# Mixture-of-experts stage: condition for the second expert pass, rank table used by each pass, and placement of the gate computation

A Trainium2 kernel in raw Bass, reviewed for correctness before it was run.

## The reference

~~~python
import jax, jax.numpy as jnp
from jax import lax
import numpy as np
D_MODEL = 1024
BATCH = 1
SEQ = 256
DEPTH = 2
ROPE_THETA = 10000.0
Q_BLOCK = 128
NORM_EPS = 1e-6
SUBLN_EPS = 1e-5
DA_HEAD_DIM = 64
DA_V_DIM = 2 * DA_HEAD_DIM
DA_WIDTH = D_MODEL // 2
DA_HEADS = DA_WIDTH // DA_V_DIM
MLA_V_DIM = 128
MLA_WIDTH = D_MODEL - DA_WIDTH
MLA_HEADS = MLA_WIDTH // MLA_V_DIM
MLA_Q_RANK = D_MODEL // 4
MLA_KV_RANK = D_MODEL // 8
MLA_NOPE_DIM = 64
MLA_ROPE_DIM = 32
MLA_QK_DIM = MLA_NOPE_DIM + MLA_ROPE_DIM
MIX_WIDTH = DA_WIDTH + MLA_WIDTH
IN_SIZES = (
    DA_HEADS * 2 * DA_HEAD_DIM,
    DA_HEADS * 2 * DA_HEAD_DIM,
    DA_HEADS * DA_V_DIM,
    MLA_Q_RANK,
    MLA_KV_RANK,
    MLA_ROPE_DIM,
)
IN_COLS = sum(IN_SIZES)
IN_SPLITS = [int(v) for v in np.cumsum(IN_SIZES)[:-1]]
FF_DENSE = 2816
N_EXPERTS = 8
TOP_K = 2
FF_EXPERT = (7 * D_MODEL) // 2
N_DENSE = (DEPTH + 1) // 2
N_MOE = DEPTH // 2
kernel_name = "hybrid_diffattn_mla_moe_encoder"
def rmsnorm(x, g, eps=NORM_EPS):
    xf = x.astype(jnp.float32)
    y = xf * lax.rsqrt(jnp.mean(xf * xf, axis=-1, keepdims=True) + eps)
    return (y * g.astype(jnp.float32)).astype(x.dtype)
def rope_tables(positions, dim):
    inv = 1.0 / (ROPE_THETA ** (jnp.arange(0, dim, 2, dtype=jnp.float32) / dim))
    ang = positions.astype(jnp.float32)[..., None] * inv
    return jnp.cos(ang), jnp.sin(ang)
def apply_rope(x, cos, sin):
    extra = x.ndim - 3
    shp = cos.shape[:2] + (1,) * extra + cos.shape[-1:]
    c, s = cos.reshape(shp), sin.reshape(shp)
    xf = x.astype(jnp.float32)
    half = x.shape[-1] // 2
    x1, x2 = xf[..., :half], xf[..., half:]
    return jnp.concatenate([x1 * c - x2 * s, x1 * s + x2 * c], axis=-1).astype(x.dtype)
def map_query_blocks(fn, q):
    b, s = q.shape[:2]
    nb = s // Q_BLOCK
    qb = jnp.moveaxis(q.reshape((b, nb, Q_BLOCK) + q.shape[2:]), 1, 0)
    out = lax.map(fn, qb)
    out = jnp.moveaxis(out, 0, 1)
    return out.reshape((b, s) + out.shape[3:])
def diff_attention(q, k, v, lam):
    scale = DA_HEAD_DIM ** -0.5
    kf = k.astype(jnp.float32)
    vf = v.astype(jnp.float32)
    def block(qb):
        s = jnp.einsum('bqhcd,bkhcd->bhcqk', qb.astype(jnp.float32), kf) * scale
        p = jax.nn.softmax(s, axis=-1)
        w = p[:, :, 0] - lam * p[:, :, 1]
        return jnp.einsum('bhqk,bkhd->bqhd', w, vf)
    return map_query_blocks(block, q)
def softmax_attention(q, k, v, scale):
    kf = k.astype(jnp.float32)
    vf = v.astype(jnp.float32)
    def block(qb):
        s = jnp.einsum('bqhd,bkhd->bhqk', qb.astype(jnp.float32), kf) * scale
        p = jax.nn.softmax(s, axis=-1)
        return jnp.einsum('bhqk,bkhd->bqhd', p, vf)
    return map_query_blocks(block, q)
def swiglu(h, w_gate, w_up, w_down):
    return (jax.nn.silu(h @ w_gate) * (h @ w_up)) @ w_down
def moe_swiglu(h, router, w_gate, w_up, w_down):
    b, s, d = h.shape
    t = h.reshape(b * s, d)
    logits = (t @ router).astype(jnp.float32)
    top_v, top_i = lax.top_k(logits, TOP_K)
    gates = jax.nn.softmax(top_v, axis=-1)
    combine = jnp.sum(jax.nn.one_hot(top_i, N_EXPERTS, dtype=jnp.float32)
                      * gates[..., None], axis=1)
    y = jnp.zeros((b * s, d), jnp.float32)
    for e in range(N_EXPERTS):
        ye = swiglu(t, w_gate[e], w_up[e], w_down[e]).astype(jnp.float32)
        y = y + combine[:, e:e + 1] * ye
    return y.reshape(b, s, d).astype(h.dtype)
def setup_inputs(seed: int = 0) -> dict:
    key = jax.random.key(seed)
    ks = jax.random.split(key, 24)
    f32 = jnp.float32
    def nrm(k, shape, fan_in):
        return jax.random.normal(k, shape, f32) * (fan_in ** -0.5)
    def gain(k, shape):
        return 1.0 + 0.01 * jax.random.normal(k, shape, f32)
    return {
        "x": jax.random.normal(ks[0], (BATCH, SEQ, D_MODEL), f32),
        "positions": jnp.tile(jnp.arange(SEQ, dtype=jnp.int32)[None, :], (BATCH, 1)),
        "w_in": nrm(ks[1], (DEPTH, D_MODEL, IN_COLS), D_MODEL),
        "w_out": nrm(ks[2], (DEPTH, MIX_WIDTH, D_MODEL), MIX_WIDTH),
        "norm_mix": gain(ks[3], (DEPTH, D_MODEL)),
        "norm_ffn": gain(ks[4], (DEPTH, D_MODEL)),
        "da_lambda_q1": 0.1 * jax.random.normal(ks[5], (DEPTH, DA_HEAD_DIM), f32),
        "da_lambda_k1": 0.1 * jax.random.normal(ks[6], (DEPTH, DA_HEAD_DIM), f32),
        "da_lambda_q2": 0.1 * jax.random.normal(ks[7], (DEPTH, DA_HEAD_DIM), f32),
        "da_lambda_k2": 0.1 * jax.random.normal(ks[8], (DEPTH, DA_HEAD_DIM), f32),
        "da_subln": gain(ks[9], (DEPTH, DA_V_DIM)),
        "mla_q_norm": gain(ks[10], (DEPTH, MLA_Q_RANK)),
        "mla_w_uq": nrm(ks[11], (DEPTH, MLA_Q_RANK, MLA_HEADS * MLA_QK_DIM), MLA_Q_RANK),
        "mla_kv_norm": gain(ks[12], (DEPTH, MLA_KV_RANK)),
        "mla_w_ukv": nrm(ks[13], (DEPTH, MLA_KV_RANK, MLA_HEADS * (MLA_NOPE_DIM + MLA_V_DIM)), MLA_KV_RANK),
        "ffn_w_gate": nrm(ks[14], (N_DENSE, D_MODEL, FF_DENSE), D_MODEL),
        "ffn_w_up": nrm(ks[15], (N_DENSE, D_MODEL, FF_DENSE), D_MODEL),
        "ffn_w_down": nrm(ks[16], (N_DENSE, FF_DENSE, D_MODEL), FF_DENSE),
        "moe_router": nrm(ks[17], (N_MOE, D_MODEL, N_EXPERTS), D_MODEL),
        "moe_w_gate": nrm(ks[18], (N_MOE, N_EXPERTS, D_MODEL, FF_EXPERT), D_MODEL),
        "moe_w_up": nrm(ks[19], (N_MOE, N_EXPERTS, D_MODEL, FF_EXPERT), D_MODEL),
        "moe_w_down": nrm(ks[20], (N_MOE, N_EXPERTS, FF_EXPERT, D_MODEL), FF_EXPERT),
        "norm_final": gain(ks[21], (D_MODEL,)),
    }
def reference(x, positions, w_in, w_out, norm_mix, norm_ffn,
              da_lambda_q1, da_lambda_k1, da_lambda_q2, da_lambda_k2, da_subln,
              mla_q_norm, mla_w_uq, mla_kv_norm, mla_w_ukv,
              ffn_w_gate, ffn_w_up, ffn_w_down,
              moe_router, moe_w_gate, moe_w_up, moe_w_down, norm_final):
    b, s, _ = x.shape
    cos_da, sin_da = rope_tables(positions, DA_HEAD_DIM)
    cos_ml, sin_ml = rope_tables(positions, MLA_ROPE_DIM)
    for l in range(DEPTH):
        h = rmsnorm(x, norm_mix[l])
        proj = h @ w_in[l]
        da_q, da_k, da_v, c_q, c_kv, k_rope = jnp.split(proj, IN_SPLITS, axis=-1)
        da_q = apply_rope(da_q.reshape(b, s, DA_HEADS, 2, DA_HEAD_DIM), cos_da, sin_da)
        da_k = apply_rope(da_k.reshape(b, s, DA_HEADS, 2, DA_HEAD_DIM), cos_da, sin_da)
        da_v = da_v.reshape(b, s, DA_HEADS, DA_V_DIM)
        lambda_init = 0.8 - 0.6 * float(np.exp(-0.3 * l))
        lam = (jnp.exp(jnp.sum(da_lambda_q1[l].astype(jnp.float32) * da_lambda_k1[l].astype(jnp.float32)))
               - jnp.exp(jnp.sum(da_lambda_q2[l].astype(jnp.float32) * da_lambda_k2[l].astype(jnp.float32)))
               + lambda_init)
        o_da = diff_attention(da_q, da_k, da_v, lam)
        o_da = rmsnorm(o_da, da_subln[l], SUBLN_EPS) * (1.0 - lambda_init)
        o_da = o_da.reshape(b, s, DA_WIDTH).astype(x.dtype)
        q = (rmsnorm(c_q, mla_q_norm[l]) @ mla_w_uq[l]).reshape(b, s, MLA_HEADS, MLA_QK_DIM)
        q = jnp.concatenate([q[..., :MLA_NOPE_DIM],
                             apply_rope(q[..., MLA_NOPE_DIM:], cos_ml, sin_ml)], axis=-1)
        kv = (rmsnorm(c_kv, mla_kv_norm[l]) @ mla_w_ukv[l]).reshape(
            b, s, MLA_HEADS, MLA_NOPE_DIM + MLA_V_DIM)
        k_nope, v_ml = kv[..., :MLA_NOPE_DIM], kv[..., MLA_NOPE_DIM:]
        k_pe = apply_rope(k_rope[:, :, None, :], cos_ml, sin_ml)
        k = jnp.concatenate([k_nope, jnp.broadcast_to(k_pe, (b, s, MLA_HEADS, MLA_ROPE_DIM))], axis=-1)
        o_ml = softmax_attention(q, k, v_ml, MLA_QK_DIM ** -0.5)
        o_ml = o_ml.reshape(b, s, MLA_WIDTH).astype(x.dtype)
        x = x + jnp.concatenate([o_da, o_ml], axis=-1) @ w_out[l]
        h = rmsnorm(x, norm_ffn[l])
        if l % 2 == 0:
            i = l // 2
            x = x + swiglu(h, ffn_w_gate[i], ffn_w_up[i], ffn_w_down[i])
        else:
            i = l // 2
            x = x + moe_swiglu(h, moe_router[i], moe_w_gate[i], moe_w_up[i], moe_w_down[i])
    return rmsnorm(x, norm_final)
_drawn_inputs = setup_inputs
def setup_inputs(seed=0):
    import zlib
    import numpy as np
    out = dict(_drawn_inputs(seed))
    spreads = {}
    factors = {'norm_ffn': 6.272,
     'da_subln': 4.694,
     'mla_q_norm': 8.0,
     'mla_kv_norm': 8.0,
     'norm_final': 5.486}
    for name, (base, spread) in spreads.items():
        noise = np.random.default_rng([zlib.crc32(name.encode()), seed]).standard_normal(out[name].shape)
        drawn = base * np.exp(spread * noise) if base else spread * noise
        out[name] = __import__('jax').numpy.asarray(drawn.astype(out[name].dtype))
    for name, factor in factors.items():
        out[name] = (out[name] * factor).astype(out[name].dtype)
    return out
~~~

## The kernel before

This version passed the check below.

Parts that the change does not touch are left out, as marked.

~~~python
from contextlib import ExitStack
import numpy as np
import concourse.bass as bass
from concourse import mybir
P = 128
D = 1024
S = 256
TOKS = S // P
KC = D // P
DEPTH = 2
NORM_EPS, SUBLN_EPS = 1e-6, 1e-5
DA_HEADS, DA_DIM, DA_V = 4, 64, 128
DA_COLS = DA_HEADS * 2 * DA_DIM
HALF = DA_DIM // 2
ML_HEADS, NOPE, ROPE, ML_V = 4, 64, 32, 128
ML_QK = NOPE + ROPE
Q_RANK, KV_RANK = 256, 128
ML_Q_COLS = ML_HEADS * ML_QK
KV_HEAD = NOPE + ML_V
KV_COLS = ML_HEADS * KV_HEAD
REST = Q_RANK + KV_RANK + ROPE
IN_COLS = 3 * DA_COLS + REST
FREQS = HALF + ROPE // 2
FF_DENSE, FF_EXPERT = 2816, 3584
EXPERTS = 8
FB = 512
DENSE_STEPS = -(-FF_DENSE // FB)
DENSE_LAST = FF_DENSE - (DENSE_STEPS - 1) * FB
STEPS = FF_EXPERT // FB
UNIT = 1024
TILE_UNITS = 4
SLOTS = 3
RING = 6
AHEAD = 5
LAYER_UNITS = (4 + 2) * TILE_UNITS
DENSE_UNITS = 2 * TILE_UNITS * DENSE_STEPS + TILE_UNITS * (DENSE_STEPS - 1) + DENSE_LAST // P
DENSE_TILES = 3 * DENSE_STEPS
STEP_UNITS, STEP_TILES = 3 * TILE_UNITS, 3
EXPERT_UNITS, EXPERT_TILES = STEPS * STEP_UNITS, STEPS * STEP_TILES
LAYER_TILES = 6
UNIT0 = (0, LAYER_UNITS + DENSE_UNITS)
TILE0 = (0, LAYER_TILES + DENSE_TILES)
MOE_UNIT, MOE_TILE = UNIT0[1] + LAYER_UNITS, TILE0[1] + LAYER_TILES
DENSE_UNIT, DENSE_TILE = LAYER_UNITS, LAYER_TILES
SHORT_TILE = DENSE_TILE + DENSE_TILES - 1
SHORT_BY = TILE_UNITS - DENSE_LAST // P
assert STEP_UNITS % RING == 0 and STEP_TILES % SLOTS == 0
JOBS = 12
DA_JOBS = DA_HEADS * TOKS
TWO_PI = 2 * np.pi
_C1 = float(np.float32(np.round(TWO_PI * 2**7) / 2**7))
_C2 = float(np.float32(np.round((TWO_PI - _C1) * 2**19) / 2**19))
_C3 = float(np.float32(TWO_PI - _C1 - _C2))
PI_DOWN = 3.1415925
NORM_PARTS, HEAD_PARTS = 4, 2
LAYER_PARTS = 2 * NORM_PARTS + HEAD_PARTS
IN_TILES = ((3 * DA_COLS, REST), (0, DA_COLS), (DA_COLS, DA_COLS), (2 * DA_COLS, DA_COLS))
def parts_before(norm):
    return norm // 2 * LAYER_PARTS + norm % 2 * (NORM_PARTS + HEAD_PARTS)
def lambda_init(layer):
    return 0.8 - 0.6 * float(np.exp(-0.3 * layer))
def rope_freqs():
    f = [1.0 / (np.float32(10000.0) ** (np.arange(0, d, 2, dtype=np.float32) / np.float32(d))) for d in (DA_DIM, ROPE)]
    return np.concatenate(f).astype(np.float32)[None, :]
class Place:
    def __init__(self, unit, tile, e=None, fb=None):
        self.unit, self.tile, self.e, self.fb = unit, tile, e, fb
    def plus(self, units, tiles):
        return Place(self.unit + units, self.tile + tiles, self.e, self.fb)
    def _dyn(self, n, per_expert, per_step):
        for reg, per in ((self.e, per_expert), (self.fb, per_step)):
            if reg is not None:
                n = reg * per + n
        return n
# ... lines 75 to 82 left out
    def freed(self, j):
        t = self.tile + j - SLOTS
        short = SHORT_BY if t >= SHORT_TILE else 0
        return self._dyn(TILE_UNITS * (t + 1) - short, EXPERT_UNITS, STEP_UNITS)
def encoder(nc, x_in, positions, w_in, w_out, norm_mix, norm_ffn, lq1, lk1, lq2, lk2, da_subln, mla_q_norm, mla_w_uq,
# ... lines 88 to 90 left out
    ALU, ACT, AX = mybir.AluOpType, mybir.ActivationFunctionType, mybir.AxisListType
    with ExitStack() as ctx:
        def sb(name, shape, dt=F32):
            return ctx.enter_context(nc.sbuf_tensor(name, shape, dt))
        def sem(name):
            return ctx.enter_context(nc.semaphore(name))
# ... lines 97 to 112 left out
        ARENA = 13184
# ... lines 114 to 195 left out
        share = sb("share", [P, TOKS, EXPERTS + 1])
        rank = [sb(f"rank{i}", [P, TOKS, EXPERTS + 1]) for i in range(2)]
        most = sb("most", [P, 1])
        over = sb("over", [P, 1])
        over_i = sb("over_i", [P, 1], I32)
        pick = sb("pick", [P, TOKS, P], F32R)
        psum = ctx.enter_context(nc.psum_tensor("psum", [P, 8, 512], F32))
# ... lines 203 to 254 left out
        def cols_of(step, moe):
            return DENSE_LAST if not moe and step == DENSE_STEPS - 1 else FB
        block = ctx.enter_context(nc.Block())
        @block.sync
        def _(sp):
            def load(place, j, src, cols=FB):
                if place.tile + j >= SLOTS:
                    sp.wait_ge(lo_ready, place.freed(j))
                if src.ndim == 3:
                    dst = raw[place.slot(j)][:, :].rearrange("p (c n) -> p c n", c=KC)[:, :, 0:cols]
                else:
                    dst = raw[place.slot(j)][:, 0:cols]
                sp.dma_start(dst, src).then_inc(loaded[place.slot(j)], 16)
# ... lines 268 to 316 left out
            attention(1)
            def experts(unit0, tile0):
                with sp.Fori(0, EXPERTS) as e:
                    first = Place(unit0, tile0, e=e)
# ... lines 321 to 327 left out
                    load(Place(unit0 + 8 + STEP_UNITS * (STEPS - 1), tile0 + 2 + STEP_TILES * (STEPS - 1), e=e), 0,
                         mdown_v[e, STEPS - 1], FB // P * D)
            experts(MOE_UNIT, MOE_TILE)
            load_gain(4)
            sp.wait_ge(flag_ready, 1)
            some_over = sp.value_load(over_i[0:1, 0:1], min_val=0, max_val=1)
            with sp.If(some_over == 1):
                experts(MOE_UNIT + EXPERTS * EXPERT_UNITS, MOE_TILE + EXPERTS * EXPERT_TILES)
            for t in range(TOKS):
                sp.wait_ge(h_ready, parts_before(4) + 2 * (t + 1))
# ... lines 338 to 340 left out
        def _(pool):
# ... lines 342 to 347 left out
            pool.affine_select(out=ident[:, :], in_=ident[:, :], compare_op=ALU.not_equal, fill=1.0, base=0,
                               pattern=[[-1, P]], channel_multiplier=1).then_inc(consts, 1)
            pool.affine_select(out=before[:, :], in_=before[:, :], compare_op=ALU.is_gt, fill=0.0, base=0,
                               pattern=[[1, P]], channel_multiplier=-1).then_inc(consts, 1)
            pool.iota(slot_no[:, :], pattern=[[1, P]], base=0, channel_multiplier=0,
                      allow_small_or_imprecise_dtypes=True).then_inc(consts, 1)
            pool.iota(expert_no[:, :, :], pattern=[[0, TOKS], [1, EXPERTS]], base=-EXPERTS, channel_multiplier=0,
                      allow_small_or_imprecise_dtypes=True).then_inc(consts, 1)
            for tab in (mask, share, rank[0], rank[1]):
                pool.memset(tab[:, :, EXPERTS:EXPERTS + 1], 0.0).then_inc(consts, 1)
        CONSTS = 11
        @block.scalar
        def _(sc):
# ... lines 361 to 377 left out
            def norm(k):
                if k:
                    sc.wait_ge(x_added, {1: 2, 2: 3, 3: 5, 4: 6}[k])
                else:
                    sc.wait_ge(x_loaded[0], 16)
                chain(sc.activation(h[:, 0, :], x[:, 0, :], ACT.Square, scale=D ** -0.5, accum_out=mean_sq[:, 0:1]))
# ... lines 384 to 395 left out
            def attention(l):
# ... lines 397 to 437 left out
                for i in range(JOBS + 3):
# ... lines 439 to 450 left out
                    if 0 <= j < JOBS:
                        n = S if j < DA_JOBS else 2 * S
                        sc.wait_ge(probs_turned, base + j + 1)
                        if j >= 2:
# ... lines 455 to 522 left out
            sc.activation(rs["e"][:, :], rs["d"][:, :], ACT.Exp).then_inc(router_exp, 1)
            def experts(unit0, tile0, fb0, tok0, e0):
                def gather_hi(e):
                    for g in range(2):
                        sc.wait_ge(gathered, (e + e0) * 4 + g + 1)
                        sc.activation(g_hi[:, 4 * g:4 * g + 4, :], bank[3 + g][:, :].rearrange("p (c t) -> p c t", c=4),
                                      ACT.Copy).then_inc(g_hi_ready, 1)
# ... lines 530 to 533 left out
                def step0(e, place, units):
                    high(place, units)
                    silu_of(place, e * STEPS + (fb0 + 1), 1, FB)
                    sc.wait_ge(give_turned, e + (e0 + 1))
                    sc.activation(giveT[:, :, :], bank[2][:, 0:S].rearrange("p (t s) -> p t s", t=TOKS),
                                  ACT.Copy).then_inc(giveT_ready, 1)
                def steps(e, reg):
                    step = Place(unit0 + 8, tile0 + 2, e=reg)
                    if reg is None:
                        step = step.plus(e * EXPERT_UNITS, e * EXPERT_TILES)
                    high(step, range(0, 9))
# ... lines 545 to 559 left out
                first = Place(unit0, tile0)
                if e0:
                    high(first, range(AHEAD))
                gather_hi(0)
                step0(0, first, range(AHEAD, 8))
                with sc.Fori(0, EXPERTS - 1) as e:
# ... lines 566 to 571 left out
                    step0(e + 1, nxt, range(1, 8))
                tail = steps(EXPERTS - 1, None)
                high(tail, [3])
                y_out(tail.plus(4, 1))
            experts(MOE_UNIT, MOE_TILE, DENSE_STEPS, DENSE_STEPS * TOKS, 0)
            sc.wait_ge(flag_ready, 1)
            some_over = sc.value_load(over_i[0:1, 0:1], min_val=0, max_val=1)
            with sc.If(some_over == 1):
                experts(MOE_UNIT + EXPERTS * EXPERT_UNITS, MOE_TILE + EXPERTS * EXPERT_TILES,
                        DENSE_STEPS + EXPERTS * STEPS, DENSE_STEPS * TOKS + EXPERTS * STEPS, EXPERTS)
            norm(4)
        @block.vector
        def _(ve):
# ... lines 585 to 597 left out
            def norm(k):
# ... lines 599 to 609 left out
                for g in range(4):
                    t, half = (g % 2, g // 2) if k < 4 else (g // 2, g % 2)
                    part = slice(half * 512, (half + 1) * 512)
                    ve.scalar_tensor_tensor(out=h[:, t, part], in0=x[:, t, part], scalar=norm_r[:, t:t + 1],
                                            in1=gain[k % 2][:, part], op0=ALU.mult, op1=ALU.mult).then_inc(h_ready, 1)
            def turn(k, first_bank):
                for g in range(4):
                    ve.wait_ge(tT_hi, 4 * k + g + 1)
                    t, c = g % 2, 4 * (g // 2)
                    at = (slice(None), slice(c, c + 4), slice(t * P, (t + 1) * P))
                    ve.tensor_tensor(hT_lo[at], bank[first_bank + g].rearrange("p (c t) -> p c t", c=4),
                                     hT_hi[at].bitcast(F32), ALU.subtract).then_inc(tT_lo, 1)
# ... lines 622 to 641 left out
            def attention(l):
# ... lines 643 to 649 left out
                ve.wait_ge(small_loaded, 80 * (l + 1))
                ve.tensor_scalar(sub_scaled[:, :], sub_gain[:, :], 1.0 - lambda_init(l), None, ALU.mult)
                ve.wait_ge(lat_sd_ready, l + 1)
                chain(ve.reciprocal(lat_r[:, :, :], lat_sd[:, :, :]))
# ... lines 654 to 691 left out
                for i in range(JOBS + 4):
# ... lines 693 to 723 left out
                    if 0 <= j < JOBS:
                        ve.wait_ge(pv_ready, base + j + 1)
                        if j < DA_JOBS:
                            t, hd = j % 2, j // 2
                            ins = ve.tensor_scalar(h[:, t, hd * P:(hd + 1) * P], bank[6 + j % 2][:, 0:P],
                                                   row_inv[:, j, 0:1], None, ALU.mult)
                        else:
                            t, pair = j % 2, (j - DA_JOBS) // 2
                            for c in range(2):
                                col = DA_HEADS * DA_V + (2 * pair + c) * P
                                ins = ve.tensor_scalar(h[:, t, col:col + P], bank[6 + j % 2][:, c * P:(c + 1) * P],
                                                       row_inv[:, j, c:c + 1], None, ALU.mult)
                        ins.then_inc(o_ready, 1)
                turn(3 * l + 1, 0)
# ... lines 738 to 756 left out
            def act_lo(count, toks, banks, chunks):
                for t in range(toks):
                    ve.wait_ge(aT_hi_ready, count + t + 1)
                    at = (slice(None), slice(0, chunks), slice(t * P, (t + 1) * P))
                    ve.tensor_tensor(aT_lo[at], bank[banks[t]][:, 0:chunks * P].rearrange("p (c t) -> p c t", c=chunks),
                                     aT_hi[at].bitcast(F32), ALU.subtract).then_inc(aT_lo_ready, 1)
            def tables():
                ve.wait_ge(sines_ready, 1)
                for t in range(TOKS):
                    for a, f, n in ((0, 0, HALF), (DA_DIM, HALF, ROPE // 2)):
                        s, s_half = sines[:, 0, t, f:f + n], sines[:, 1, t, f:f + n]
                        ve.tensor_scalar(sin_t[:, t, a:a + n], s, -1.0, None, ALU.mult)
                        ve.tensor_copy(sin_t[:, t, a + n:a + 2 * n], s)
                        for i in range(2):
# ... lines 771 to 775 left out
                for l in range(DEPTH):
                    ins = ve.tensor_scalar(neg_lam[:, l:l + 1], neg_lam[:, l:l + 1], -lambda_init(l), None, ALU.add)
                chain(ins)
            norm(0)
# ... lines 780 to 784 left out
            for t in range(TOKS):
                ins = ve.tensor_scalar(angle[:, t, :], freq[:, :], pos_f[:, t:t + 1], None, ALU.mult)
            chain(ins)
            chain(ve.tensor_scalar(turns_i[:, :, :], angle[:, :, :], 1 / TWO_PI, None, ALU.mult))
            chain(ve.tensor_copy(turns_f[:, :, :], turns_i[:, :, :]))
            for c in (_C1, _C2, _C3):
# ... lines 791 to 804 left out
                step = Place(DENSE_UNIT + 8, DENSE_TILE + 2, fb=i)
                low(step, range(0, AHEAD))
                act_lo(i * TOKS, TOKS, (2, 3), FB // P)
                low(step, range(AHEAD, 12))
                multiply(step.used(7), i + 2, TOKS, (2, 3), FB)
            last = Place(DENSE_UNIT + 8 + STEP_UNITS * (DENSE_STEPS - 2), DENSE_TILE + 2 + STEP_TILES * (DENSE_STEPS - 2))
            low(last, range(0, AHEAD), DENSE_LAST)
            act_lo((DENSE_STEPS - 2) * TOKS, TOKS, (2, 3), FB // P)
            low(last, range(AHEAD, 8), DENSE_LAST)
            low(last, range(8, 12))
            multiply(last.used(7), DENSE_STEPS, TOKS, (2, 3), DENSE_LAST)
            low(last, range(12, 12 + DENSE_LAST // P))
            act_lo((DENSE_STEPS - 1) * TOKS, TOKS, (2, 3), DENSE_LAST // P)
            low(Place(UNIT0[1], TILE0[1]), range(4), REST)
            low(Place(UNIT0[1], TILE0[1]), [4])
            ve.wait_ge(unit_used, Place(UNIT0[1], TILE0[1]).used(-1))
            for t in range(TOKS):
                for half in range(2):
                    xs = x[:, t, half * 512:(half + 1) * 512]
                    ins = ve.tensor_tensor(xs, xs, bank[4 + 2 * t + half][:, :], ALU.add)
            ins.then_inc(x_added, 1)
            norm(2)
            turn(3, 4)
            attention(1)
            ve.wait_ge(routed_ps, 1)
            shape = [P, TOKS, EXPERTS]
            def wide(a):
                return a[:, :].unsqueeze(2).to_broadcast(shape)
            chain(ve.tensor_copy(logit_halves[:, :, :, :],
                                 bank[5][:, 0:TOKS * 2 * EXPERTS].rearrange("p (t i e) -> p t i e", t=TOKS, i=2)))
            chain(ve.tensor_tensor(rt["logits"][:, :, :], logit_halves[:, :, 0, :], logit_halves[:, :, 1, :], ALU.add))
            ve.wait_ge(consts, CONSTS)
            def best(logits, m, eq, cand, i, onehot):
                chain(ve.tensor_reduce(rs[m][:, :], rt[logits][:, :, :], AX.X, ALU.max))
                chain(ve.tensor_tensor(rt[eq][:, :, :], rt[logits][:, :, :], wide(rs[m]), ALU.is_equal))
                chain(ve.tensor_tensor(rt[cand][:, :, :], rt[eq][:, :, :], expert_no[:, :, :], ALU.mult))
                chain(ve.tensor_reduce(rs[i][:, :], rt[cand][:, :, :], AX.X, ALU.min))
                chain(ve.tensor_tensor(rt[onehot][:, :, :], expert_no[:, :, :], wide(rs[i]), ALU.is_equal))
            best("logits", "m1", "eq", "cand", "i1", "first")
            chain(ve.scalar_tensor_tensor(out=rt["logits2"][:, :, :], in0=rt["first"][:, :, :], scalar=-3e38,
                                          in1=rt["logits"][:, :, :], op0=ALU.mult, op1=ALU.add))
            best("logits2", "m2", "eq2", "cand2", "i2", "second")
            ve.tensor_tensor(rs["d"][:, :], rs["m2"][:, :], rs["m1"][:, :], ALU.subtract).then_inc(router_d, 1)
            ve.tensor_tensor(mask[:, :, 0:EXPERTS], rt["first"][:, :, :], rt["second"][:, :, :], ALU.add).then_inc(mask_ready, 1)
            for t in range(TOKS):
                ve.wait_ge(h_hi_ready, t + 1)
                ve.tensor_tensor(h_lo[:, t, :], h[:, t, :], h_hi[:, t, :].bitcast(F32), ALU.subtract).then_inc(h_split, 1)
            ve.wait_ge(ranked_ps, 1)
            ranks = bank[6][:, 0:TOKS * EXPERTS].rearrange("p (t e) -> p t e", t=TOKS)
            chain(ve.tensor_copy(rank[0][:, :, 0:EXPERTS], ranks))
            def gates():
                ve.wait_ge(router_exp, 1)
                chain(ve.tensor_scalar(rs["e1"][:, :], rs["e"][:, :], 1.0, None, ALU.add))
                chain(ve.reciprocal(rs["g1"][:, :], rs["e1"][:, :]))
                chain(ve.tensor_tensor(rs["g2"][:, :], rs["g1"][:, :], rs["e"][:, :], ALU.mult))
                ve.tensor_tensor(rt["w1"][:, :, :], rt["first"][:, :, :], wide(rs["g1"]), ALU.mult)
                chain(ve.tensor_tensor(rt["w2"][:, :, :], rt["second"][:, :, :], wide(rs["g2"]), ALU.mult))
                chain(ve.tensor_tensor(share[:, :, 0:EXPERTS], rt["w1"][:, :, :], rt["w2"][:, :, :], ALU.add))
                ve.tensor_scalar(rank[1][:, :, 0:EXPERTS], ranks, -float(P), None, ALU.add)
                chain(ve.tensor_reduce(most[:, :], bank[6][:, TOKS * EXPERTS:(TOKS + 1) * EXPERTS], AX.X, ALU.max))
                chain(ve.tensor_scalar(over[:, :], most[:, :], float(P), None, ALU.is_gt))
                ve.tensor_copy(over_i[:, :], over[:, :]).then_inc(flag_ready, 1)
            def experts(unit0, tile0, fb0, tok0, e0, ranks):
                def col(table, t, e):
                    return table[:, t, bass.ds(e, 1)] if not isinstance(e, int) else table[:, t, e:e + 1]
                def choose(e):
                    for t in range(TOKS):
                        ins = ve.tensor_scalar(pick[:, t, :], slot_no[:, :], col(ranks, t, e), col(mask, t, e),
                                               ALU.is_equal, ALU.mult)
                    ins.then_inc(pick_ready, 1)
                def gather_lo(e):
                    for g in range(2):
                        ve.wait_ge(gathered, (e + e0) * 4 + g + 3)
                        ve.tensor_copy(g_lo[:, 4 * g:4 * g + 4, :],
                                       bank[3 + g][:, :].rearrange("p (c t) -> p c t", c=4)).then_inc(g_lo_ready, 1)
                def add_out(e):
                    for g in range(4):
                        ve.wait_ge(scattered, (e + e0) * 4 + g + 1)
                        t, half = g % 2, g // 2
                        xs = x[:, t, half * 512:(half + 1) * 512]
                        ve.tensor_tensor(xs, xs, bank[(7, 2, 1, 7)[g]][:, :], ALU.add).then_inc(scatter_added, 1)
                def step0(e, place, add):
                    gather_lo(e)
                    for t in range(TOKS):
                        ins = ve.tensor_scalar(give[:, t, :], slot_no[:, :], col(ranks, t, e), col(share, t, e),
                                               ALU.is_equal, ALU.mult)
                    ins.then_inc(give_ready, 1)
                    choose(e + 1)
                    if add:
                        low(place, range(1, 4))
                        add_out(e - 1)
                        low(place, range(4, 8))
                    else:
                        low(place, range(AHEAD, 8))
                def steps(e, reg):
                    step = Place(unit0 + 8, tile0 + 2, e=reg)
                    if reg is None:
                        step = step.plus(e * EXPERT_UNITS, e * EXPERT_TILES)
                    low(step, range(0, AHEAD))
                    multiply(step.used(-1), e * STEPS + (fb0 + 1), 1, (1,), FB)
                    low(step, range(AHEAD, 9))
                    act_lo(e * STEPS + tok0, 1, (2,), FB // P)
                    low(step, range(9, 12))
                    multiply(step.used(7), e * STEPS + (fb0 + 2), 1, (1,), FB)
                    with ve.Fori(0, STEPS - 2) as i:
                        step = Place(step.unit + STEP_UNITS, step.tile + STEP_TILES, e=reg, fb=i)
                        low(step, range(0, AHEAD))
                        act_lo(e * STEPS + i + (tok0 + 1), 1, (2,), FB // P)
                        low(step, range(AHEAD, 12))
                        multiply(step.used(7), e * STEPS + i + (fb0 + 3), 1, (1,), FB)
                    tail = Place(step.unit + STEP_UNITS * (STEPS - 2), step.tile + STEP_TILES * (STEPS - 2), e=reg)
                    low(tail, range(2))
                    act_lo(e * STEPS + (tok0 + STEPS - 1), 1, (2,), FB // P)
                    low(tail, range(2, 4))
                    return tail.plus(4, 1)
                first = Place(unit0, tile0)
                choose(0)
                if e0:
                    low(first, range(AHEAD))
                else:
                    gates()
                step0(0, first, False)
                with ve.Fori(0, EXPERTS - 1) as e:
                    nxt = steps(e, e)
                    low(nxt, [0])
                    step0(e + 1, nxt, True)
                steps(EXPERTS - 1, None)
                add_out(EXPERTS - 1)
                ve.wait_ge(scatter_added, (e0 + EXPERTS) * 4)
            experts(MOE_UNIT, MOE_TILE, DENSE_STEPS, DENSE_STEPS * TOKS, 0, rank[0])
            ve.wait_ge(flag_ready, 1)
            some_over = ve.value_load(over_i[0:1, 0:1], min_val=0, max_val=1)
            with ve.If(some_over == 1):
                experts(MOE_UNIT + EXPERTS * EXPERT_UNITS, MOE_TILE + EXPERTS * EXPERT_TILES,
                        DENSE_STEPS + EXPERTS * STEPS, DENSE_STEPS * TOKS + EXPERTS * STEPS, EXPERTS, rank[1])
            ve.sem_inc(x_added, 1)
            norm(4)
        @block.tensor
        def _(pe):
            def product(out_ap, a_hi, a_lo, b_hi, b_lo, first, last):
                pe.matmul(out_ap, a_hi, b_hi, start=first, stop=False)
                pe.matmul(out_ap, a_hi, b_lo, start=False, stop=False)
                return pe.matmul(out_ap, a_lo, b_hi, start=False, stop=last)
            def columns(place, i0, a_hi, a_lo, toks, banks, cols, turned_now=None):
                for u in range(TILE_UNITS):
                    if turned_now is not None and u % 2 == 0:
                        pe.wait_ge(tT_lo, 4 * turned_now + u + 2)
                    pe.wait_ge(lo_ready, place.used(i0 + u))
                    r = place.ring(i0 + u)
                    for c in range(2):
                        k = 2 * u + c
                        for t in range(toks):
                            tk = slice(t * P, (t + 1) * P)
                            w = slice(c * 512, c * 512 + cols)
                            ins = product(bank[banks[t]][:, 0:cols], a_hi[:, k, tk], a_lo[:, k, tk],
                                          w_hi[r][:, w], w_lo[r][:, w], k == 0, k == KC - 1)
                    ins.then_inc(unit_used, 1)
            def down(place, i0, toks, banks, chunks, first, last):
                for c in range(chunks):
                    pe.wait_ge(lo_ready, place.used(i0 + c))
                    r = place.ring(i0 + c)
                    for t in range(toks):
                        tk = slice(t * P, (t + 1) * P)
                        for half in range(2):
                            w = slice(half * 512, (half + 1) * 512)
                            ins = product(bank[banks[2 * t + half]][:, :], aT_hi[:, c, tk], aT_lo[:, c, tk],
                                          w_hi[r][:, w], w_lo[r][:, w], first and c == 0, last and c == chunks - 1)
                    ins.then_inc(unit_used, 1)
            def turn(k, first_bank, waits):
                for g in range(4):
                    pe.wait_ge(*waits[g])
                    t, c0 = g % 2, 4 * (g // 2)
                    for c in range(4):
                        ins = pe.transpose(bank[first_bank + g][:, c * P:(c + 1) * P], h[:, t, (c0 + c) * P:(c0 + c + 1) * P],
                                           ident[:, :])
                    ins.then_inc(turned, 1)
            def turn_norm(k, norm, first_bank):
                turn(k, first_bank, [(h_ready, parts_before(norm) + g + 1) for g in range(4)])
            def attention(l):
                place = Place(UNIT0[l], TILE0[l])
                turn_norm(3 * l, 2 * l, 4)
                columns(place, 0, hT_hi, hT_lo, TOKS, (0, 1), REST, 3 * l)
                columns(place, 4, hT_hi, hT_lo, TOKS, (2, 3), FB)
                pe.wait_ge(lat_ready, l + 1)
                pe.wait_ge(v_copied, 2 * l + 1)
                for c in range(2):
                    for t in range(TOKS):
                        ins = pe.transpose(bank[0][:, c * S + t * P:c * S + (t + 1) * P], latent[:, t, c * P:(c + 1) * P], ident[:, :])
                ins.then_inc(lat_turned, 1)
                for t in range(TOKS):
                    ins = pe.transpose(bank[1][:, t * P:(t + 1) * P], latent[:, t, Q_RANK:], ident[:, :])
                ins.then_inc(lat_turned, 1)
                columns(place, 8, hT_hi, hT_lo, TOKS, (4, 5), FB)
                pe.wait_ge(small_loaded, 80 * (l + 1))
                pe.wait_ge(cqT_ready, l + 1)
# ... lines 1000 to 1034 left out
                for i in range(JOBS + 3):
                    j = i
                    if j < JOBS:
# ... lines 1038 to 1043 left out
                        for c in range(2):
                            if j < DA_JOBS:
                                part = slice(c * DA_DIM, (c + 1) * DA_DIM)
                                q, k = qT_da[part, j // 2, t * P:(t + 1) * P], kT_da[part, j // 2, :]
                            else:
                                hd = 2 * ((j - DA_JOBS) // 2) + c
                                q, k = qT_ml[0:ML_QK, hd, t * P:(t + 1) * P], kT_ml[0:ML_QK, hd, :]
# ... lines 1051 to 1053 left out
                    if 0 <= j < JOBS:
                        pe.wait_ge(mix_ready, base + j + 1)
                        if j >= 2:
                            pe.wait_ge(probsT_ready, base + j - 1)
                        for c in range(1 if j < DA_JOBS else 2):
                            for kc in range(TOKS):
                                src = mixed[j % 2][:, kc * P:(kc + 1) * P] if j < DA_JOBS else probs[j % 2][:, c, kc * P:(kc + 1) * P]
                                ins = pe.transpose(bank[4 + j % 2][:, c * S + kc * P:c * S + (kc + 1) * P], src, ident[:, :])
                        ins.then_inc(probs_turned, 1)
                    j = i - 3
                    if 0 <= j < JOBS:
                        pe.wait_ge(probsT_ready, base + j + 1)
                        if j >= 2:
                            pe.wait_ge(o_ready, base + j - 1)
                        for c in range(1 if j < DA_JOBS else 2):
                            for kc in range(TOKS):
                                if j < DA_JOBS:
                                    v = v_da[:, kc, (j // 2) * DA_V:(j // 2 + 1) * DA_V]
                                else:
                                    hd = 2 * ((j - DA_JOBS) // 2) + c
                                    v = v_ml[:, kc, hd * ML_V:(hd + 1) * ML_V]
# ... lines 1075 to 1079 left out
                for n in range(2):
                    columns(place, 16 + 4 * n, hT_hi, hT_lo, TOKS, (4 + 2 * n, 5 + 2 * n), FB, None if n else 3 * l + 1)
                turn_norm(3 * l + 2, 2 * l + 1, 0)
            def turn_act(count, toks, banks, chunks):
# ... lines 1084 to 1091 left out
            Y = (4, 5, 6, 7)
            def dense_step(place, count, cols, first, turned_now=None):
                if not (isinstance(count, int) and count == 1):
                    pe.wait_ge(silu_ready, count - 1)
# ... lines 1096 to 1098 left out
                columns(place, 4, hT_hi, hT_lo, TOKS, (2, 3), cols)
                if first is not None:
                    down(place, 8, TOKS, Y, FB // P, first, False)
                turn_act(count, TOKS, (2, 3), cols // P)
            dense_step(Place(DENSE_UNIT, DENSE_TILE), 1, FB, None, 2)
            dense_step(Place(DENSE_UNIT + 8, DENSE_TILE + 2), 2, FB, True)
            with pe.Fori(0, DENSE_STEPS - 3) as i:
# ... lines 1106 to 1124 left out
            E = EXPERTS
# ... lines 1126 to 1130 left out
            pe.matmul(bank[6][:, 2 * E:3 * E], ones[:, :], m[1], start=False, stop=True).then_inc(ranked_ps, 1)
            def experts(unit0, tile0, fb0, tok0, e0):
                def gather(e, lo):
                    src = h_lo if lo else h_hi
                    if isinstance(e, int) and e0 == 0:
                        pe.wait_ge(*((h_split, TOKS) if lo else (h_hi_ready, TOKS)))
                    for g in range(2):
                        if lo:
                            pe.wait_ge(g_hi_ready, (e + e0) * 2 + g + 1)
                        for c in range(4):
                            k = 4 * g + c
# ... lines 1142 to 1145 left out
                def step0(e, place, after):
                    pe.wait_ge(g_lo_ready, (e + e0) * 2 + 2)
                    columns(place, 0, g_hi, g_lo, 1, (0,), FB)
                    pe.wait_ge(give_ready, e + (e0 + 1))
                    if after:
                        pe.wait_ge(scatter_added, (e + e0) * 4)
                    for t in range(TOKS):
                        ins = pe.transpose(bank[2][:, t * P:(t + 1) * P], give[:, t, :], ident[:, :])
                    ins.then_inc(give_turned, 1)
                    columns(place, 4, g_hi, g_lo, 1, (1,), FB)
                def steps(e, reg):
                    step = Place(unit0 + 8, tile0 + 2, e=reg)
                    if reg is None:
                        step = step.plus(e * EXPERT_UNITS, e * EXPERT_TILES)
                    pe.wait_ge(silu_ready, e * STEPS + (fb0 + 1))
                    columns(step, 0, g_hi, g_lo, 1, (0,), FB)
                    pe.wait_ge(giveT_ready, e + (e0 + 1))
                    turn_act(e * STEPS + (fb0 + 1), 1, (2,), FB // P)
                    columns(step, 4, g_hi, g_lo, 1, (1,), FB)
# ... lines 1165 to 1179 left out
                def scatter(e):
                    for g in range(4):
                        t, half = g % 2, g // 2
                        pe.wait_ge(y_ready, (e + e0) * 2 + half + 1)
                        if g == 3:
                            pe.wait_ge(scatter_added, (e + e0) * 4 + 1)
                        pe.matmul(bank[(7, 2, 1, 7)[g]][:, :], giveT[:, t, :], y_sb[:, half * 512:(half + 1) * 512],
                                  start=True, stop=True).then_inc(scattered, 1)
                pe.wait_ge(pick_ready, e0 + (e0 // EXPERTS) + 1)
                gather(0, False)
                gather(0, True)
                step0(0, Place(unit0, tile0), e0 > 0)
                with pe.Fori(0, EXPERTS - 1) as e:
                    tail = steps(e, e)
                    pe.wait_ge(pick_ready, e + (e0 + e0 // EXPERTS + 2))
                    gather(e + 1, False)
                    finish(e, tail)
                    gather(e + 1, True)
                    scatter(e)
                    step0(e + 1, tail.plus(4, 1), True)
                tail = steps(EXPERTS - 1, None)
                finish(EXPERTS - 1, tail)
                scatter(EXPERTS - 1)
            experts(MOE_UNIT, MOE_TILE, DENSE_STEPS, DENSE_STEPS * TOKS, 0)
            pe.wait_ge(flag_ready, 1)
            some_over = pe.value_load(over_i[0:1, 0:1], min_val=0, max_val=1)
            with pe.If(some_over == 1):
                experts(MOE_UNIT + EXPERTS * EXPERT_UNITS, MOE_TILE + EXPERTS * EXPERT_TILES,
                        DENSE_STEPS + EXPERTS * STEPS, DENSE_STEPS * TOKS + EXPERTS * STEPS, EXPERTS)
_INS = ["x", "positions", "w_in", "w_out", "norm_mix", "norm_ffn", "da_lambda_q1", "da_lambda_k1", "da_lambda_q2",
        "da_lambda_k2", "da_subln", "mla_q_norm", "mla_w_uq", "mla_kv_norm", "mla_w_ukv", "ffn_w_gate", "ffn_w_up",
        "ffn_w_down", "moe_router", "moe_w_gate", "moe_w_up", "moe_w_down", "norm_final"]
def kernel(**inputs):
# ... lines 1213 to 1216 left out
    for name in _INS + ["rope_freqs"]:
        a = rope_freqs() if name == "rope_freqs" else np.ascontiguousarray(inputs[name])
        arrays[f"in_{name}"] = a
        args.append(nc.dram_tensor(f"in_{name}", a.shape, mybir.dt.from_np(a.dtype), kind="ExternalInput").ap())
    out = nc.dram_tensor("out_x", (1, S, D), mybir.dt.float32, kind="ExternalOutput").ap()
# ... lines 1222 to 1225 left out
~~~

## The change

The expert stage gathers at most 128 tokens per expert in one pass, and a second pass under a runtime flag takes the tokens ranked 128 and above. This version raises the flag whenever any expert has a token, so both passes always run. It also exchanges the rank tables: the first pass serves the high ranks and the second the low ones. Since the first pass now needs `rank[1]`, which `gates()` writes, `gates()` moves ahead of the first `choose(0)`. The sum over both passes should equal the reference as before.

~~~diff
--- before.py
+++ after.py
@@ -861,9 +861,9 @@
                 chain(ve.tensor_tensor(rt["w2"][:, :, :], rt["second"][:, :, :], wide(rs["g2"]), ALU.mult))
                 chain(ve.tensor_tensor(share[:, :, 0:EXPERTS], rt["w1"][:, :, :], rt["w2"][:, :, :], ALU.add))
                 ve.tensor_scalar(rank[1][:, :, 0:EXPERTS], ranks, -float(P), None, ALU.add)
                 chain(ve.tensor_reduce(most[:, :], bank[6][:, TOKS * EXPERTS:(TOKS + 1) * EXPERTS], AX.X, ALU.max))
-                chain(ve.tensor_scalar(over[:, :], most[:, :], float(P), None, ALU.is_gt))
+                chain(ve.tensor_scalar(over[:, :], most[:, :], 0.0, None, ALU.is_gt))
                 ve.tensor_copy(over_i[:, :], over[:, :]).then_inc(flag_ready, 1)
             def experts(unit0, tile0, fb0, tok0, e0, ranks):
                 def col(table, t, e):
                     return table[:, t, bass.ds(e, 1)] if not isinstance(e, int) else table[:, t, e:e + 1]
@@ -917,27 +917,27 @@
                     act_lo(e * STEPS + (tok0 + STEPS - 1), 1, (2,), FB // P)
                     low(tail, range(2, 4))
                     return tail.plus(4, 1)
                 first = Place(unit0, tile0)
+                if e0 == 0:
+                    gates()
                 choose(0)
                 if e0:
                     low(first, range(AHEAD))
-                else:
-                    gates()
                 step0(0, first, False)
                 with ve.Fori(0, EXPERTS - 1) as e:
                     nxt = steps(e, e)
                     low(nxt, [0])
                     step0(e + 1, nxt, True)
                 steps(EXPERTS - 1, None)
                 add_out(EXPERTS - 1)
                 ve.wait_ge(scatter_added, (e0 + EXPERTS) * 4)
-            experts(MOE_UNIT, MOE_TILE, DENSE_STEPS, DENSE_STEPS * TOKS, 0, rank[0])
+            experts(MOE_UNIT, MOE_TILE, DENSE_STEPS, DENSE_STEPS * TOKS, 0, rank[1])
             ve.wait_ge(flag_ready, 1)
             some_over = ve.value_load(over_i[0:1, 0:1], min_val=0, max_val=1)
             with ve.If(some_over == 1):
                 experts(MOE_UNIT + EXPERTS * EXPERT_UNITS, MOE_TILE + EXPERTS * EXPERT_TILES,
-                        DENSE_STEPS + EXPERTS * STEPS, DENSE_STEPS * TOKS + EXPERTS * STEPS, EXPERTS, rank[1])
+                        DENSE_STEPS + EXPERTS * STEPS, DENSE_STEPS * TOKS + EXPERTS * STEPS, EXPERTS, rank[0])
             ve.sem_inc(x_added, 1)
             norm(4)
         @block.tensor
         def _(pe):
~~~

## The check

The check is the build for the chip, then a run in the instruction-level simulator with its race detector on. The run must end, and the outputs must be finite and agree with the reference within bounds. The ways it can end:

A. it passes
B. a data race: two accesses to the same memory (SBUF, PSUM or DRAM) that nothing orders, a PSUM bank conflict among them
C. a semaphore race: a wait that different increments can meet, or an increment or clear that is not ordered with a wait and can change what the wait sees
D. deadlock or hang: instructions wait on each other for ever, whether the build finds the cycle, the simulator stops, or the run times out
E. NaN or inf turns up in an output or on the way
F. wrong values: finite, but they differ from the reference by more than the check allows
G. a read of memory that was never written or still holds another tile's data, or an access out of bounds
H. the build refuses the kernel: no space, an operand or instruction that the hardware rules do not allow, or a check of the builder such as low-precision accumulation
I. the chip stops the program with an error

## The review, before the run

The second pass now always runs and does nearly all the useful work. With 256 tokens, top 2 and 8 experts, the mean load is 64, so the old test against 128 was probably never met. The risk therefore lies in counts offset by `e0`, `fb0` and `tok0` that may never have run.

**Moved `gates()`.** It waits on `router_exp`, which ACT raises before entering its `experts`. That needs only `router_d`, which VectorE issued earlier. Nothing on that path needs `pick_ready`, so there is no cycle. Its bank 6 reads now come before `choose(0)` lets PE gather, which is safer than before.

**`rank[1]` read after write.** The writing `tensor_scalar` is not chained, but two chained instructions follow it before `choose(0)`. The same pattern (`w1` unchained, `w2` chained, then `share`) ran in the passing version. Column 8 of both rank tables, `mask` and `share` is memset and covered by `CONSTS`. `gates` uses the outer PSUM view `ranks`; the parameter of `experts` does not shadow it.

**Flag.** The largest total exceeds 0, so `over_i` is 1, within `max_val=1`. SP, ACT, VectorE and PE each wait for `flag_ready` before loading it, so all four take the branch.

**Counts in pass two (`e0` = 8).**
- `pick_ready`: nine per pass. PE first waits for 8+1+1 = 10, which is the second `choose(0)`. The loop waits for e+11, matching `choose(e+1)`.
- `gathered`: 32 after pass one. ACT waits for 33 and 34, VectorE for 35 and 36.
- `g_hi_ready` reaches 16 per pass; PE waits for 17 and 18. `g_lo_ready` waits for 18.
- `give_ready`, `give_turned` and `giveT_ready` each wait for e+9 after 8.
- `scatter_added`: `after` is true, and PE waits for 32, which `add_out(7)` has reached. The end wait is 64.
- The silu base is 6+56 = 62 and the `aT` base is 12+56 = 68, both matching 56 steps in pass one.
- Units: 118+672 = 790, and 118 and 790 are both 4 modulo 6. Tiles: 30+168 = 198, and both are 0 modulo 3. Ring and slot phases hold, and `freed` keeps the same short-tile correction.

**Start of pass two.** ACT does `high(first, range(AHEAD))` and VectorE does `low(first, range(AHEAD))`. Both then continue with `range(AHEAD, 8)`, so no unit is skipped or doubled. The five early units need only units that PE finished in pass one. Unit 6 needs unit 0 used, and PE reaches that once `gather_lo(0)` is done; VectorE does that before `low(5..7)`.

**Buffers across the pass boundary.** `pick` is rewritten after VectorE saw `gathered` reach 32. `give` is rewritten after the next gather, which follows the old transposes in PE order. Banks 1, 2 and 7 are released by `scatter_added` 32, and bank 0 by the last activation of pass one. Banks 3 and 4 are released by `g_lo_ready` 16. `h_hi` and `h_lo` serve every expert and no visible code rewrites them. `h` is rewritten only in `norm(4)`, behind `x_added` 6, which VectorE raises after the branch.

**Numerics.** For loads up to 128, pass one has ranks minus 128 all negative, so `pick` and `give` are zero. Zeros flow through the products and silu, and `x` gains zero. Pass two covers ranks 0 to 127. Each routed token is counted once for any load up to 256.

**Static state.** No `chain` call is visible inside the pass-two branch, and `gates()` is still emitted once.

The least trusted place is the omitted bodies of PE `finish`, `turn_act` and ACT `y_out`. A constant there in place of `fb0`, `tok0` or `e0` would show only now. The visible calls pass these offsets consistently.

Chances: A 82%, B 4%, C 2%, D 5%, E 1%, F 4%, G 1%, H 1%, I 0%.

Forecast: A

## The result

The version passed the check.

## An earlier try

An earlier version of this change read memory that it had not written, or went out of bounds:

~~~text
RuntimeError: Attempt to read data for sbuf tensor rank1 (id: 92) accessed memory that's uninitialized
~~~

From that version to this one:

~~~diff
--- before.py
+++ after.py
@@ -912,23 +912,23 @@
                         act_lo(e * STEPS + i + (tok0 + 1), 1, (2,), FB // P)
                         low(step, range(AHEAD, 12))
                         multiply(step.used(7), e * STEPS + i + (fb0 + 3), 1, (1,), FB)
                     tail = Place(step.unit + STEP_UNITS * (STEPS - 2), step.tile + STEP_TILES * (STEPS - 2), e=reg)
                     low(tail, range(2))
                     act_lo(e * STEPS + (tok0 + STEPS - 1), 1, (2,), FB // P)
                     low(tail, range(2, 4))
                     return tail.plus(4, 1)
                 first = Place(unit0, tile0)
+                if e0 == 0:
+                    gates()
                 choose(0)
                 if e0:
                     low(first, range(AHEAD))
-                else:
-                    gates()
                 step0(0, first, False)
                 with ve.Fori(0, EXPERTS - 1) as e:
                     nxt = steps(e, e)
                     low(nxt, [0])
                     step0(e + 1, nxt, True)
                 steps(EXPERTS - 1, None)
                 add_out(EXPERTS - 1)
                 ve.wait_ge(scatter_added, (e0 + EXPERTS) * 4)
             experts(MOE_UNIT, MOE_TILE, DENSE_STEPS, DENSE_STEPS * TOKS, 0, rank[1])
~~~

## Which parts matter

Each of these was run through the same check:

- the change without its part at lines 865 to 865 (from `chain(ve.tensor_scalar(over[:, :], most[:, :], float(P), None, ALU.is_`) of the kernel before: gave wrong values ("output 0 (1, 256, 1024): relative error 6.956e-01 (under 2e-2 is asked for); farthest at (0, 54, 107): 13.059980392456055 for -5.196139335632324")
- the change without its part at lines 921 to 921 (from `choose(0)`) of the kernel before: read memory that it had not written, or went out of bounds ("RuntimeError: Attempt to read data for sbuf tensor rank1 (id: 92) accessed memory that's uninitialized")
- the change without its part at lines 924 to 925 (from `else:`) of the kernel before: passed the check

## Why

The change was only sound if three things held together: the flag, the order of the first `rank[1]` read, and the offset counts. The runs with parts left out settle the first two directly.

**Flag.** Pass one now gets `rank[1]`, which holds rank minus 128, and pass two gets `rank[0]`. The comparison of `most` with `0.0` under `ALU.is_gt` sends SP, ACT, VectorE and PE into pass two.

With the old threshold kept, the check reports "relative error 6.956e-01". Both passes together cover every rank, so that result means the flag stayed 0 and pass two was skipped. It follows that no expert in this input had more than 128 tokens. Every routed token's value in `rank[1]` was therefore negative, and `mask` and `share` are zero for the rest, the memset column 8 included. So `pick` and `give` were zero in pass one, and pass two supplied the whole expert output.

SP, ACT, VectorE and PE each wait on `flag_ready` before loading `over_i`, so all four take the same branch.

**First read of `rank[1]`.** `choose(0)` reads `col(ranks, t, e)`, and in the printed code only `gates()` writes columns 0 to 7 of `rank[1]`.
- In the earlier try `gates()` stood after `choose(0)`, and the simulator stopped with "sbuf tensor rank1 (id: 92) accessed memory that's uninitialized".
- Dropping only the inserted call gives the same message. In that version the old call is gone too, so pass one never runs `gates()`.
- Dropping only the removal of the old `else` branch passes. `gates()` then runs twice, rewrites the same values and takes `flag_ready` to 2, which the `wait_ge(flag_ready, 1)` waits accept. The early call is the necessary part; removing the late one is tidying.

Within VectorE, the `rank[1]` write is not itself chained. The chained reduce into `most`, the chained comparison and the `over_i` copy all stand between it and `choose(0)`.

The move closes no cycle. `gates()` waits for `router_exp`. ACT raises it before its own `experts`, and VectorE has already issued `router_d` by then.

**Offset counts.** Pass two starts at unit 118 + 672 = 790 and tile 30 + 168 = 198.
- 118 and 790 both leave 4 modulo `RING`, and 30 and 198 both leave 0 modulo `SLOTS`, so ring and slot phases match.
- `freed` for tile 198 looks at tile 195 and gives 4 × 196 − 2 = 782. That is exactly the first unit after tile 195.
- `pick_ready` rises 9 times per pass, because `choose` runs for 0 to 8. PE's first wait in pass two is 8 + 1 + 1 = 10, the second `choose(0)`.
- `scatter_added` is 32 after pass one, which is what PE waits for before reusing bank 2.

A `pick_ready` wait without the `e0 // EXPERTS` term would ask for 9 and be met by pass one's last `choose`, before `pick` was refilled (not run).

**Double counting.** The two tables differ by 128 and `slot_no` covers 0 to 127, so each routed token matches, for each of its experts, in one pass only. Giving `rank[0]` to both passes would add the expert output twice (not run).

**Not settled.** No run shown has an expert with more than 128 tokens, so pass one carrying nonzero high ranks is not run. The bodies of `chain`, `finish` and `y_out` are not printed in full. That their offsets are right rests on the passing run, not on reading.

## On a chip

No chip run is shown, so the time spent on two full passes over the expert weights and the real overlap of their loads stay open. The Trainium skill's page "VectorE: DVE Perf Modes" says that program order alone does not make a VectorE read after write safe, and that in the cases measured a semaphore or one intervening VectorE instruction removed the stale read. The code has three instructions between the `rank[1]` write and `choose(0)`, so that hazard looks covered, though not by a chip run.

## The review in hindsight

The forecast was right. Two steps decided it.

The first was asking who writes `rank[1]` before `choose(0)` reads it: "two chained instructions follow it before `choose(0)`". The earlier try and the run without the inserted call both stop on an uninitialised read of `rank1`, and by the printed code its first read is in `choose(0)`.

The second was counting pass two from real bases: units 118 and 790, tiles 30 and 198, `pick_ready` 10, `scatter_added` 32. The passing run exercised all of these, since the flag was 1.

The review also said of the old test that it "was probably never met". The run with the old threshold confirms this for the checked input: the expert output went missing.

The remark that the bank 6 reads now come before `choose(0)` lets PE gather is true of the order. It was not needed for passing, because the version with `gates()` both before and after `choose(0)` passed as well. The phrase "all negative" leaves out column 8 of `rank[1]`, which is zero and is read by `choose(8)`; `mask` is zero there, so the conclusion holds. No step that carried weight led to a wrong conclusion.

## What to carry to other kernels

When a change swaps which table a pass reads, find the first read of the new table and confirm that its writer comes earlier, and check what orders the write before the read, since program order on one engine is not enough on a chip; here a writer placed one call too late stopped the run as an uninitialised read. When work moves behind a runtime flag, check that the flag is set for the checked input, since a skipped pass can give finite but wrong values. When a branch begins to run, recount every semaphore and ring offset from the totals that the earlier pass leaves.
